# A change to a kernel

A Trainium2 kernel in raw Bass. Each change is traced through the code before it is run; then its result is given, and at the end why.

## The inputs

From the reference program:

~~~python
D_MODEL = 1024
BATCH = 1
SEQ = 512
DEPTH = 2
N_MEM = 256
N_MIXERS = 2
N_GLA = (DEPTH + 1) // 2
N_CONV = DEPTH // 2
GLA_HEADS = 4
GLA_DK = 128
GLA_DV = 256
GLA_QK = GLA_HEADS * GLA_DK
GLA_V = GLA_HEADS * GLA_DV
GLA_GATE_RANK = 16
GLA_GATE_NORM = 16.0
GLA_CHUNK = 64
CONV_CH = D_MODEL
CONV_WIDTH = 31
MEM_HEADS = 4
MEM_DH = 128
MEM_W = MEM_HEADS * MEM_DH
D_FF = 2816
ALPHA = (2 * DEPTH) ** 0.25
BETA = (8 * DEPTH) ** -0.25
LN_EPS = 1e-5
RMS_EPS = 1e-6
GLA_IN = 2 * GLA_QK + 2 * GLA_V + GLA_GATE_RANK + MEM_W
GLA_OUT_IN = GLA_V + MEM_W
CONV_IN = 2 * CONV_CH + MEM_W
CONV_OUT_IN = CONV_CH + MEM_W
kernel_name = "hybrid_gla_conformer_deepnorm_memory"
_drawn_inputs = setup_inputs
def setup_inputs(seed: int = 0) -> dict:
    key = jax.random.key(seed)
    ks = jax.random.split(key, 20)
    nrm = lambda k, shape, s: jax.random.normal(k, shape, jnp.float32) * s
    return {
        "x": nrm(ks[0], (BATCH, SEQ, D_MODEL), 1.0),
        "mem": nrm(ks[1], (BATCH, N_MEM, D_MODEL), 1.0),
        "ln_g": 1.0 + nrm(ks[2], (DEPTH, 3, D_MODEL), 0.01),
        "ln_b": nrm(ks[3], (DEPTH, 3, D_MODEL), 0.01),
        "ffn1_w_gu": nrm(ks[4], (DEPTH, D_MODEL, 2 * D_FF), D_MODEL ** -0.5),
        "ffn1_w_down": nrm(ks[5], (DEPTH, D_FF, D_MODEL), BETA * D_FF ** -0.5),
        "ffn2_w_gu": nrm(ks[6], (DEPTH, D_MODEL, 2 * D_FF), D_MODEL ** -0.5),
        "ffn2_w_down": nrm(ks[7], (DEPTH, D_FF, D_MODEL), BETA * D_FF ** -0.5),
        "mem_w_kv": nrm(ks[8], (DEPTH, D_MODEL, 2 * MEM_W), D_MODEL ** -0.5),
        "gla_w_in": nrm(ks[9], (N_GLA, D_MODEL, GLA_IN), D_MODEL ** -0.5),
        "gla_w_gate2": nrm(ks[10], (N_GLA, GLA_GATE_RANK, GLA_QK), GLA_GATE_RANK ** -0.5),
        "gla_b_gate": nrm(ks[11], (N_GLA, GLA_QK), 0.01),
        "gla_g_onorm": 1.0 + nrm(ks[12], (N_GLA, GLA_DV), 0.01),
        "gla_w_out": nrm(ks[13], (N_GLA, GLA_OUT_IN, D_MODEL), BETA * GLA_OUT_IN ** -0.5),
        "conv_w_in": nrm(ks[14], (N_CONV, D_MODEL, CONV_IN), D_MODEL ** -0.5),
        "conv_w_dw": nrm(ks[15], (N_CONV, CONV_WIDTH, CONV_CH), CONV_WIDTH ** -0.5),
        "conv_b_dw": nrm(ks[16], (N_CONV, CONV_CH), 0.01),
        "conv_ln_g": 1.0 + nrm(ks[17], (N_CONV, CONV_CH), 0.01),
        "conv_ln_b": nrm(ks[18], (N_CONV, CONV_CH), 0.01),
        "conv_w_out": nrm(ks[19], (N_CONV, CONV_OUT_IN, D_MODEL), BETA * CONV_OUT_IN ** -0.5),
    }
def setup_inputs(seed=0):
    import zlib
    import numpy as np
    out = dict(_drawn_inputs(seed))
    spreads = {}
    factors = {'gla_w_gate2': 3.108,
     'gla_b_gate': 24.252,
     'gla_g_onorm': 55.629,
     'conv_b_dw': 8.0,
     'conv_ln_g': 53.668,
     'conv_ln_b': 54.165,
     'mem': 3.328,
     'mem_w_kv': 3.24}
    for name, (base, spread) in spreads.items():
        noise = np.random.default_rng([zlib.crc32(name.encode()), seed]).standard_normal(out[name].shape)
        drawn = base * np.exp(spread * noise) if base else spread * noise
        out[name] = __import__('jax').numpy.asarray(drawn.astype(out[name].dtype))
    for name, factor in factors.items():
        out[name] = (out[name] * factor).astype(out[name].dtype)
    return out
~~~

## The kernel

This version passes the check below. Parts that the changes do not touch are left out, as marked.

~~~python
from contextlib import ExitStack
import concourse.bass as bass
from concourse import mybir
ALU = mybir.AluOpType
ACT = mybir.ActivationFunctionType
F32 = mybir.dt.float32
F32R = mybir.dt.float32r
I32 = mybir.dt.int32
AX_X = mybir.AxisListType.X
P = 128
SEQ = 512
D = 1024
DK = D // P
# ... lines 14 to 18 left out
HEADS = 4
# ... lines 20 to 24 left out
PAD = WIDTH - 1
# ... lines 26 to 42 left out
FFN_N = [8, 70, 108, 168]
GLA_N, GLA_OUT_N = 46, 62
CONV_N, CONV_OUT_N = 146, 160
DIAG_N = CONV_N + 10
N_CHUNKS = 206
DOWN_K = [4, 4, 7, 7]
# ... lines 49 to 58 left out
PLAIN = 2
# ... lines 60 to 67 left out
UNIT = [0, 2, 4, 6, 8, 9, 11]
# ... lines 69 to 97 left out
def build(nc, a, out):
# ... lines 99 to 101 left out
    with ExitStack() as ctx:
        def sem(name):
            return ctx.enter_context(nc.semaphore(name))
# ... lines 105 to 114 left out
        tiny = sb("tiny", [P, 72])
# ... lines 116 to 118 left out
        ones = sb("ones", [P, P])
# ... lines 120 to 127 left out
        raw = sb("raw", [P, 2, 8, 256])
        whi = sb("whi", [P, 2, 8, 256], F32R)
        wlo = sb("wlo", [P, 2, 8, 256], F32R)
# ... lines 131 to 169 left out
        _, _, b_hi_c, _, b_lo_c = views(("conv_in3", [P, DK, PAD + SEQ], F32), ("align_c3", [P, SEQ - DK * PAD % SEQ], F32),
# ... lines 171 to 194 left out
        T_SUM = [(x11, x12, x11), (x12, x12, x22), (x22, x22, x11), (x21, x21, x22)]
# ... lines 196 to 200 left out
        rows_loaded, first_loaded, consts, gate_w_loaded = (
            sem(n) for n in ("rows_loaded", "first_loaded", "consts", "gate_w_loaded"))
        x_loaded = [sem("x_loaded0"), sem("x_loaded1")]
        mem_loaded = [sem("mem_loaded0"), sem("mem_loaded1")]
        raw_loaded = [sem("raw_loaded0"), sem("raw_loaded1")]
        hi_ready, lo_ready, w_used = sem("hi_ready"), sem("lo_ready"), sem("w_used")
        tr_done, tr_evac = sem("tr_done"), sem("tr_evac")
        mem_hi_ready, mem_ready = sem("mem_hi_ready"), sem("mem_ready")
        kv_evac, kv_stored, kv_loaded, first_hi, first_lo = (
            sem(n) for n in ("kv_evac", "kv_stored", "kv_loaded", "first_hi", "first_lo"))
        silu_done, mul_done, h_hi_done, h_done = (
            sem(n) for n in ("silu_done", "mul_done", "h_hi_done", "h_done"))
        y_even, y_evac, res_done, u0_ready, u_acc, q_acc, sq_done = (
            sem(n) for n in ("y_even", "y_evac", "res_done", "u0_ready", "u_acc", "q_acc", "sq_done"))
        shift_mm, shift_ready, stats_mm, stat_step, var_ready, rs_ready, rstd_diag, mean_mm, rstd_mm = (
            sem(n) for n in ("shift_mm", "shift_ready", "stats_mm", "stat_step", "var_ready",
                             "rs_ready", "rstd_diag", "mean_mm", "rstd_mm"))
        y_half, u_half, sq_half, q_half = (sem(n) for n in ("y_half", "u_half", "sq_half", "q_half"))
        centred, normed, affine_done, x_hi_ready, x_ready = (
            sem(n) for n in ("centred", "normed", "affine_done", "x_hi_ready", "x_ready"))
        gla_evac, z_mm, gate_act, gate_in, gate_chain, exps, prods = (
            sem(n) for n in ("gla_evac", "z_mm", "gate_act", "gate_in", "gate_chain",
                             "exps", "prods"))
        scores_mm, max_done, neg_max_done, p_exp, inv_done, p_norm, pt_mm, pt_evac, mo_mm, mo_hi_done, mo_done = (
            sem(n) for n in ("scores_mm", "max_done", "neg_max_done", "p_exp", "inv_done", "p_norm",
                             "pt_mm", "pt_evac", "mo_mm", "mo_hi_done", "mo_done"))
        kdt_mm, kdt_evac, att_mm, att_evac, ds_mm, state_done, o_mm, o_read, ss_done = (
            sem(n) for n in ("kdt_mm", "kdt_evac", "att_mm", "att_evac", "ds_mm", "state_done",
                             "o_mm", "o_read", "ss_done"))
        reset_done, att_clear, tap_init = sem("reset_done"), sem("att_clear"), sem("tap_init")
        rms_mm, rms_var, rms_rs, rms_diag, rms_bcast, y_scaled, y_ready, y_hi_done, y_done, gla_masks = (
            sem(n) for n in ("rms_mm", "rms_var", "rms_rs", "rms_diag", "rms_bcast", "y_scaled",
                             "y_ready", "y_hi_done", "y_done", "gla_masks"))
        diag_built, diag_stored = sem("diag_built"), sem("diag_stored")
        diag_loaded = [sem("diag_loaded0"), sem("diag_loaded1")]
        early_loaded, early_hi_done, early_done, early_stored = (
            sem(n) for n in ("early_loaded", "early_hi_done", "early_done", "early_stored"))
        conv_lo_loaded = [sem("conv_lo_loaded0"), sem("conv_lo_loaded1")]
        w_sum, ex_hi_ready, ex_lo_ready, part_mm, part_done, t_sum, t_hi_ready, t_ready = (
            sem(n) for n in ("w_sum", "ex_hi_ready", "ex_lo_ready", "part_mm", "part_done", "t_sum", "t_hi_ready", "t_ready"))
        conv_evac, glu_done, taps_done, conv_pad, tap_split, cin_hi_done, cin_done = (
# ... lines 242 to 248 stand in the diff
            def load(n, s, src, free=None):
                if not isinstance(n, int) or n >= 2:
                    if free is None:
                        sp.wait_ge(lo_ready, n - 1)
                    else:
                        sp.wait_ge(hi_ready, free)
                sp.dma_start(raw[:, s, 0:src.shape[1], 0:src.shape[2]], src).then_inc(raw_loaded[s], 16)
            def cols(w, c0, width=256):
                return w[:, :, bass.ds(c0, width)]
            def ffn(f):
# ... lines 259 to 261 left out
                n0 = FFN_N[f]
# ... lines 263 to 269 left out
                else:
# ... lines 271 to 279 left out
                    if f < 3:
# ... lines 281 to 283 left out
                        sp.wait_ge(x_ready, x_base((LN_GLA_OUT, LN_FFN[1])[f - 1]) + DK)
# ... lines 285 to 294 left out
                def down_loads(p, cs):
                    for c in cs:
                        k, kc = sum(DOWN_K[:c]), DOWN_K[c]
# ... lines 298 to 305 left out
            def diagonals(g):
                kc = TAPS_K[g]
                sp.wait_ge(w_used, DIAG_N + g - 1)
                for half, to in enumerate((whi, wlo)):
# ... lines 310 to 334 left out
            mem = a["mem"][0].rearrange("(b p) d -> p b d", p=P)
            w0 = a["mem_w_kv"][0].rearrange("(k p) n -> p k n", p=P)
            for i in range(2):
                half = slice(4 * i, 4 * i + 4)
# ... lines 339 to 345 stand in the diff
                    i = n - 5
                    sp.dma_start(xin[:, :, i * 512:(i + 1) * 512], x_rows[:, :, i * 512:(i + 1) * 512]).then_inc(x_loaded[i], 16)
            load_parameters()
            ffn(0)
# ... lines 350 to 355 left out
            sp.wait_ge(x_ready, x_base(LN_FFN[0]) + DK)
# ... lines 357 to 366 left out
            def conv_load(j, free=None):
# ... lines 368 to 370 left out
                if free is None:
                    sp.wait_ge(lo_ready, n + j - 1)
                else:
                    sp.wait_ge(hi_ready, free)
                c = CONV_BLOCK[j]
                for g in range(2):
                    sp.dma_start(raw[:, j % 2, :, g * P:(g + 1) * P],
                                 cols(w, g * D + c * P, P)).then_inc(raw_loaded[j % 2], 16)
            for j in range(4):
                conv_load(j)
            sp.wait_ge(x_ready, x_base(LN_FFN[2]) + DK)
# ... lines 382 to 384 left out
            for j in range(3, 10):
                sp.wait_ge(w_used, n + j - 1)
                for g in range(2):
                    col = 2 * D + 256 * (j - 4) + P * g if CONV_BLOCK[j] is None else g * D + CONV_BLOCK[j] * P
                    sp.dma_start(wlo[:, j % 2, :, g * P:(g + 1) * P].bitcast(F32),
# ... lines 390 to 399 left out
            for name, tiles in (("ln_g", gain), ("ln_b", offset)):
                for j in range(2):
                    row = a[name][DEPTH - 1, 2, 512 * j:512 * j + 512]
                    sp.dma_start(tiles[j], row.partition_broadcast(P)).then_inc(gain_loaded, 16)
# ... lines 404 to 413 left out
        def _(pool):
            def split_lo(n, s, kc=8, width=256, after_dve=False):
                pool.wait_ge(hi_ready, n + 1)
                if after_dve:
                    pool.wait_ge(lo_ready, n)
                nc.gpsimd.tensor_tensor(wlo[:, s, 0:kc, 0:width], raw[:, s, 0:kc, 0:width],
                                        whi[:, s, 0:kc, 0:width].bitcast(F32), ALU.subtract).then_inc(lo_ready, 1)
            def spare_lo_parts(ln, n0):
                to = a_spare(ln)
                for i in range(2):
                    pool.wait_ge(hi_ready, n0 + 4 + i + 1)
                    pool.wait_ge(lo_ready, n0 + 4 + i)
                    nc.gpsimd.tensor_tensor(to[:, 1, A_K * i:A_K * i + A_K, :], raw[:, i, 0:A_K, :],
                                            to[:, 0, A_K * i:A_K * i + A_K, :].bitcast(F32), ALU.subtract).then_inc(lo_ready, 1)
            def lo_of(base, ks, tok, lo, hi):
                for k in ks:
                    pool.wait_ge(x_hi_ready, base + k + 1)
                    if base:
                        pool.wait_ge(affine_done, base - DK + k + 1)
                    nc.gpsimd.tensor_tensor(lo[:, k, tok], u[:, k, tok], hi[:, k, tok].bitcast(F32),
                                            ALU.subtract).then_inc(x_ready, 1)
            def rsqrt(ln, h):
                part = slice(blocks(ln, h)[0], blocks(ln, h)[-1] + 1)
                pool.wait_ge(var_ready, UNIT[ln] + h + 1)
                nc.gpsimd.tensor_tensor(rs[:, part], var[:, part], minus_half[:, part], ALU.pow).then_inc(rs_ready, 1)
# ... lines 439 to 443 left out
            def weight_sums(f, i, s):
                q = summed(f, i, s)
                pool.wait_ge(raw_loaded[s], 16 * (FFN_N[f] // 2 + (3 if f == 3 else 1) + i))
# ... lines 447 to 463 left out
            nc.gpsimd.memset(ones[:, :], 1.0).then_inc(consts, 1)
            nc.gpsimd.memset(ident[:, :], 0.0).then_inc(consts, 1)
            pool.wait_ge(consts, 2)
            nc.gpsimd.affine_select(out=ident[:, :], in_=ident[:, :], compare_op=ALU.not_equal, fill=1.0,
                                    base=0, pattern=[[-1, P]], channel_multiplier=1).then_inc(consts, 1)
# ... lines 469 to 471 left out
            nc.gpsimd.tensor_tensor(w_tap_lo[:, :], w_dw[:, PE_C * WIDTH:(PE_C + 2) * WIDTH], w_tap_hi[:, :].bitcast(F32),
                                    ALU.subtract).then_inc(tap_split, 1)
# ... lines 474 to 485 left out
            for i in range(PLAIN):
                diagonal(i)
            pool.wait_ge(t_ready, 4)
            for i in range(PLAIN, FK // 2):
# ... lines 490 to 497 left out
            nc.gpsimd.affine_select(out=m, in_=m, compare_op=ALU.is_ge, fill=0.0, base=0,
# ... lines 499 to 501 left out
            for s in range(2):
                pool.wait_ge(hi_ready, GLA_N + 2 + s + 1)
                pool.wait_ge(lo_ready, GLA_N + 2 + s)
                nc.gpsimd.tensor_tensor(whi[:, s, 0:4, RANK:2 * RANK], raw[:, s, 0:4, 0:RANK],
                                        whi[:, s, 0:4, 0:RANK].bitcast(F32), ALU.subtract).then_inc(lo_ready, 1)
            split_lo(GLA_N + 5, 1, after_dve=True)
            with pool.Fori(1, 5) as i:
                split_lo(GLA_N + 4 + 2 * i, 0)
                split_lo(GLA_N + 5 + 2 * i, 1)
            split_lo(GLA_N + 14, 0)
            split_lo(GLA_N + 15, 1)
            pool.wait_ge(rms_var, 1)
            nc.gpsimd.tensor_tensor(rms_r, rms_v, minus_half, ALU.pow).then_inc(rms_rs, 1)
            split_lo(GLA_OUT_N, 0, A_K)
            split_lo(GLA_OUT_N + 1, 1, A_K)
            split_lo(GLA_OUT_N + 3, 1, B_K, after_dve=True)
            spare_lo_parts(LN_GLA_OUT, GLA_OUT_N)
            split_lo(GLA_OUT_N + 7, 1, B_K, after_dve=True)
            norm(LN_GLA_OUT)
            all_weight_sums(1)
            norm(LN_FFN[1])
            all_weight_sums(2)
            norm(LN_FFN[2])
            nc.gpsimd.memset(conv_in[:, :, 0:PAD], 0.0).then_inc(conv_pad, 1)
# ... lines 526 to 532 stand in the diff
            split_lo(CONV_OUT_N + 7, 1, B_K, after_dve=True)
            norm(LN_CONV_OUT)
            all_weight_sums(3)
            rsqrt(LN_FFN[3], 0)
            rsqrt(LN_FFN[3], 1)
        @block.scalar
        def _(act):
            def split_hi(turn, s, kc=8, width=256, late=False, used=None):
                n = 2 * turn + s
                if isinstance(n, int) and n >= N_CHUNKS:
                    return
                if not isinstance(n, int) or n >= 2:
                    act.wait_ge(w_used, n - 1 if used is None else used)
                loads = turn + 1 if not isinstance(turn, int) or n < DIAG_N else turn + 3
                if late:
                    loads = turn + 3
                elif isinstance(n, int) and CONV_N <= n < DIAG_N:
                    loads += sum(c is not None for c in CONV_BLOCK[s:n - CONV_N + 1:2])
                act.wait_ge(raw_loaded[s], 16 * loads)
                nc.scalar.copy(whi[:, s, 0:kc, 0:width], raw[:, s, 0:kc, 0:width]).then_inc(hi_ready, 1)
            def extra_hi(f, i, s):
                q = summed(f, i, s)
                act.wait_ge(w_sum, 4 * q + 4)
                nc.scalar.copy(ex_hi[s][:, 2], s4).then_inc(ex_hi_ready, 1)
                nc.scalar.copy(ex_hi[s][:, 0:2], s12[s][:, :, :, :]).then_inc(ex_hi_ready, 1)
            def next_hi(f, i, s):
                last = isinstance(i, int) and i == FK // 2 - 1
                if not isinstance(i, int) or PLAIN <= i + 1 < FK // 2:
                    act.wait_ge(w_sum, 4 * summed(f, i + 1, s) + 4)
                split_hi(FFN_N[f] // 2 + i + 1, s, DOWN_K[s] if last else 8, late=f == 3)
            def h_hi_parts(f, ks):
                for k in ks:
                    nc.scalar.copy(h_hi[:, k, :], hid[:, k, :]).then_inc(h_hi_done, 1)
            def ffn_pair(f, i):
                by_sums = not isinstance(i, int) or i >= PLAIN
                sums_next = not isinstance(i, int) or PLAIN <= i + 1 < FK // 2
                act.wait_ge(w_used, FFN_N[f] + 2 * i + 1)
# ... lines 570 to 572 left out
                if by_sums:
                    for n, b in enumerate((0, 3, 2, 1)):
                        tok = slice(n % 2 * HALF, n % 2 * HALF + HALF)
                        nc.scalar.activation(act_out[n // 2][:, tok], bank[b][:, tok], ACT.Silu).then_inc(silu_done, 1)
                else:
                    for t in range(2):
                        nc.scalar.activation(act_out[t], bank[t][:, :], ACT.Silu).then_inc(silu_done, 1)
# ... lines 580 to 584 left out
                act.wait_ge(w_used, FFN_N[f] + 2 * i + 2)
# ... lines 586 to 588 left out
                if isinstance(i, int) and i == 0:
                    if f == 0:
                        act.wait_ge(kv_stored, 64)
                    for j, (to, _, _) in enumerate(T_SUM):
                        act.wait_ge(t_sum, 4 * f + j + 1)
                        nc.scalar.copy(t_hi[:, j], to).then_inc(t_hi_ready, 1)
                if f in (1, 2) and (not isinstance(i, int) or 0 < i <= EARLY):
                    act.wait_ge(early_loaded, 16 * (EARLY * (f - 1) + i))
                    nc.scalar.copy(early_hi[:, :, :], early_raw[:, :, :]).then_inc(early_hi_done, 1)
# ... lines 598 to 619 left out
            def spare_split_hi(f):
                n = FFN_N[f] + FK + 14
                act.wait_ge(res_done, RES_BASE[LN_FFN[f]] + RES_PER * DK)
                act.wait_ge(raw_loaded[0], 16 * (n // 2 + 1 if f < 3 else n // 2 + 3))
                nc.scalar.copy(spare_hi[:, 0:DOWN_K[2], :], raw[:, 0, 0:DOWN_K[2], :]).then_inc(hi_ready, 1)
# ... lines 625 to 642 left out
            def out_proj(ln, n0):
# ... lines 644 to 646 left out
                for i in range(2):
                    act.wait_ge(raw_loaded[i], 16 * (t0 + 3 if n0 < DIAG_N else t0 + 5))
                    nc.scalar.copy(a_spare(ln)[:, 0, A_K * i:A_K * i + A_K, :], raw[:, i, 0:A_K, :]).then_inc(hi_ready, 1)
# ... lines 650 to 655 left out
            def affine(ln, h, ks, hi, g_row, b_row, func=ACT.Identity):
                tok, done = tokens(ln, h), DK * (UNIT[ln] + h)
                def rounded(k):
                    act.wait_ge(affine_done, done + k + 1)
                    nc.scalar.copy(hi[:, k, tok], u[:, k, tok]).then_inc(x_hi_ready, 1)
                for k in ks:
                    act.wait_ge(normed, done + k + 1)
# ... lines 663 to 688 left out
            def ffn(f):
# ... lines 690 to 696 left out
                if f < 3:
                    norm(LN_FFN[f], (FFN_N[f] + FK) // 2 + 8)
# ... lines 699 to 714 left out
            def probs_back(m, h):
# ... lines 716 to 718 left out
                if g:
                    act.wait_ge(mo_mm, g)
                nc.scalar.copy(probs_t[:, 0, :], bank[6][:, :]).then_inc(pt_evac, 1)
                if m == 1:
                    act.wait_ge(pt_mm, 2 * g + 2)
                    nc.scalar.copy(probs_t[:, 1, :], bank[7][:, :]).then_inc(pt_evac, 1)
            def mo_hi_copy(m, h):
                g = HEADS * m + h
                act.wait_ge(mo_mm, g + 1)
                nc.scalar.copy(mo_hi_of[m][:, h, :], bank[7][:, :]).then_inc(mo_hi_done, 1)
            def x_part(k0):
                for k in range(k0, k0 + 4):
                    act.wait_ge(tr_done, 1 + DK + k)
                    nc.scalar.copy(u[:, k, :], bank[4 + k % 4][:, :]).then_inc(tr_evac, 1)
                    act.wait_ge(tr_evac, 1 + k)
                    nc.scalar.copy(xhi[:, k, :], u[:, k, :]).then_inc(x_hi_ready, 1)
            for k in range(DK):
                act.wait_ge(tr_done, 1 + k)
                nc.scalar.copy(mem_hi[:, k, :], bank[4 + k % 4][:, 0:NMEM]).then_inc(mem_hi_ready, 1)
                if k == 3:
                    act.wait_ge(first_loaded, 16)
                    for i in (0, 2):
                        nc.scalar.copy(whi[:, 0, i:i + 2, :], raw[:, 0, i:i + 2, :]).then_inc(first_hi, 1)
# ... lines 742 to 748 stand in the diff
                for t in range(2):
                    c = n % 4
                    to = kv_t[:, n // 4, 2 * c + t, :] if c < 2 else kv_v[:, n // 4, t, (c - 2) * 256:(c - 1) * 256]
                    nc.scalar.copy(to, bank[2 * (n % 2) + t][:, 0:NMEM]).then_inc(kv_evac, 1)
                if n in (4, 5):
                    x_part(4 * (n - 4))
                if n == 6:
                    act.wait_ge(tr_done, 2 * DK + 1)
                    nc.scalar.copy(prm[:, :], bank[4][:, 0:ROWS]).then_inc(tr_evac, 1)
                    act.wait_ge(tr_done, 2 * DK + 2)
                    nc.scalar.copy(w_dw[:, :], bank[5][:, 0:DK * WIDTH]).then_inc(tr_evac, 1)
                    act.wait_ge(tr_evac, DK + 2)
                    nc.scalar.copy(w_tap_hi[:, :], w_dw[:, PE_C * WIDTH:(PE_C + 2) * WIDTH]).then_inc(tap_split, 1)
# ... lines 762 to 771 left out
            def step(j, kc=8, width=256):
                act.wait_ge(w_used, GLA_N + j + 1)
                split_hi(t0 + (j + 2) // 2, j % 2, kc, width)
# ... lines 775 to 795 left out
            def to_sbuf(dst, b):
                nc.scalar.copy(dst, bank[b][:, :]).then_inc(gla_evac, 1)
# ... lines 798 to 830 left out
            def kd_evac(h):
                act.wait_ge(kdt_mm, h + 1)
                nc.scalar.copy(bk[:, h, :], bank[4][:, :]).then_inc(kdt_evac, 1)
            def r_evac(j):
                act.wait_ge(w_used, GLA_N + 12 + j + 1)
                for t in range(2):
                    nc.scalar.activation(r_act(2 * j + t), bank[R_BANK[j][t]][:, :], ACT.Silu).then_inc(gla_evac, 1)
            kd_evac(0)
            mo_hi_copy(0, 3)
            for h in range(HEADS):
# ... lines 841 to 844 left out
                for e, tmp in ((0, exp_a), (1, exp_b)):
                    b = bank[e][:, :]
                    act.wait_ge(o_mm, 2 * h + e + 1)
                    nc.scalar.copy(u[:, 2 * h + e, :], b).then_inc(o_read, 1)
# ... lines 849 to 853 left out
            for k in range(8):
# ... lines 855 to 860 left out
                nc.scalar.copy(y_hi[:, k, :], u[:, k, :]).then_inc(y_hi_done, 1)
# ... lines 862 to 868 left out
            def gated(j):
                n, b = GLU_EVAC.index(2 * (j + 1)), 2 * (j % 2)
                act.wait_ge(w_used, CONV_N + j + 1)
                nc.scalar.copy(conv_in[:, GLU_BLOCK[n], PAD:PAD + SEQ], bank[b][:, :]).then_inc(conv_evac, 1)
# ... lines 873 to 880 left out
            for c in range(2):
                conv_step(4 + c)
                for t in range(2):
                    nc.scalar.copy(qm_c[:, 2 * c + t, :], bank[2 * c + t][:, :]).then_inc(conv_evac, 1)
# ... lines 885 to 888 left out
            act.wait_ge(x_ready, x_base(LN_FFN[2]) + DK)
# ... lines 890 to 899 left out
            for t in range(2):
                act.wait_ge(glu_done, 4 + t + 1)
                nc.scalar.copy(cin_hi[:, t, :], conv_in[:, PE_C + t, :]).then_inc(cin_hi_done, 1)
            normalise(1, 1)
            act.sem_inc(hi_ready, len(TAPS_K))
# ... lines 905 to 916 left out
            split_hi(CONV_OUT_N // 2, 0, A_K)
            probs_back(1, 3)
            mo_hi_copy(1, 3)
            squares(LN_CONV, 2)
# ... lines 921 to 929 stand in the diff
            ln = LN_FFN[3]
            def last_affine(h, *ks):
                affine(ln, h, ks, None, ROW_G + LN_ROW[ln] * DK, ROW_B + LN_ROW[ln] * DK)
            half_squares(ln, 0, range(6, DK))
            last_affine(0, 0, 1, 2, 3, 4)
            half_squares(ln, 1, range(6, DK))
            last_affine(0, 5, 6, 7)
            for i in range(4):
                act.wait_ge(fin_mm, i + 1)
                nc.scalar.copy(out_pairs[:, 2 * i:2 * i + 2, 0:2 * P],
                               bank[FIN_BANK[i]][:, :].rearrange("p (k r) -> p k r", k=2)).then_inc(fin_act, 1)
        @block.vector
        def _(dve):
            def split_lo(n, s, kc=8, width=256):
                dve.wait_ge(hi_ready, n + 1)
                if not isinstance(n, int) or n:
                    dve.wait_ge(lo_ready, n)
                nc.vector.tensor_tensor(wlo[:, s, 0:kc, 0:width], raw[:, s, 0:kc, 0:width],
                                        whi[:, s, 0:kc, 0:width].bitcast(F32), ALU.subtract).then_inc(lo_ready, 1)
            def extra_lo(f, i, s):
                q = summed(f, i, s)
                dve.wait_ge(ex_hi_ready, 2 * q + 1)
                nc.vector.tensor_tensor(ex_lo[s][:, 2], s4, ex_hi[s][:, 2].bitcast(F32), ALU.subtract).then_inc(ex_lo_ready, 1)
# ... lines 953 to 966 stand in the diff
            def x_sums_lo(f):
                for j, (to, _, _) in enumerate(T_SUM):
                    dve.wait_ge(t_hi_ready, 4 * f + j + 1)
                    nc.vector.tensor_tensor(t_lo[:, j], to, t_hi[:, j].bitcast(F32), ALU.subtract).then_inc(t_ready, 1)
            def h_lo_parts(f, ks):
                for k in ks:
                    dve.wait_ge(h_hi_done, FK * f + k + 1)
# ... lines 974 to 985 stand in the diff
                    dve.wait_ge(w_used, FFN_N[f] + 2 * i + 2)
                    dve.wait_ge(silu_done, gated_by(f, i) + t + 1)
# ... lines 988 to 993 stand in the diff
                r6, r3 = bank[b + 2][:, 0:HALF], bank[b + 3][:, HALF:SEQ]
                dve.wait_ge(part_mm, 4 * q + step + 1)
                if step == 0:
                    nc.vector.tensor_scalar(r6, r1, -1.0, None, ALU.mult).then_inc(part_done, 1)
                elif step == 1:
                    nc.vector.tensor_copy(p5_copy[:, :], r5).then_inc(part_done, 1)
                elif step == 2:
                    dve.wait_ge(part_done, 4 * q + 2)
                    nc.vector.scalar_tensor_tensor(out=r3, in0=r6, scalar=-1.0, in1=p5_copy[:, :], op0=ALU.mult,
                                                   op1=ALU.subtract).then_inc(part_done, 1)
                else:
                    nc.vector.tensor_tensor(r5, r6, p5_copy[:, :], ALU.add).then_inc(part_done, 1)
            def summed_pair(f, i):
# ... lines 1007 to 1015 stand in the diff
                    nc.vector.tensor_tensor(early_lo[:, :, :], early_raw[:, :, :], early_hi[:, :, :].bitcast(F32),
# ... lines 1017 to 1023 stand in the diff
                if last:
# ... lines 1025 to 1030 stand in the diff
                    dve.wait_ge(silu_done, gated_by(f, i) + m + 1)
                    nc.vector.tensor_tensor(hid[:, bass.ds(2 * i + m // 2, 1), tok],
                                            act_out[m // 2][:, tok].rearrange("p (a s) -> p a s", a=1),
                                            bank[b][:, tok].rearrange("p (a s) -> p a s", a=1), ALU.mult).then_inc(mul_done, 1)
            def blk(x, d):
# ... lines 1036 to 1051 left out
            def take_shift(ln):
                dve.wait_ge(y_evac, Y_BASE[ln] + 1)
                dve.wait_ge(shift_ready, ln + 1)
                nc.vector.tensor_tensor(u[:, 0, :], u[:, 0, :], shift, ALU.subtract).then_inc(u0_ready, 1)
            def scaled_x(ln, d):
# ... lines 1057 to 1060 left out
                else:
                    nc.vector.scalar_tensor_tensor(out=u[:, d, :], in0=src[:, d, :], scalar=ALPHA, in1=shift,
                                                   op0=ALU.mult, op1=ALU.subtract).then_inc(res_done, 1)
# ... lines 1064 to 1066 left out
            def residual_pair(ln, p, n_used, coef, banks, between=None, scaled=()):
                for t in range(2):
                    d = 2 * p + t
                    if t == 1 and between is not None:
                        split_lo(*between)
# ... lines 1072 to 1174 left out
            def statistics(ln, h):
                unit, bs = UNIT[ln] + h, blocks(ln, h)
                part, c0, nb = slice(bs[0], bs[-1] + 1), 2 * bs[0], len(bs)
# ... lines 1178 to 1206 left out
            def c_low(ks):
                for k in ks:
                    dve.wait_ge(x_hi_ready, x_base(LN_CONV, 0) + k + 1)
                    dve.wait_ge(affine_done, x_base(LN_CONV, 0) - DK + k + 1)
                    nc.vector.tensor_tensor(c_lo[:, k, :], u[:, k, :], c_hi[:, k, :].bitcast(F32),
                                            ALU.subtract).then_inc(x_ready, 1)
            def norm(ln, h):
                unit, tok, bs = UNIT[ln] + h, tokens(ln, h), blocks(ln, h)
                part = slice(bs[0], bs[-1] + 1)
# ... lines 1216 to 1227 left out
                nc.vector.tensor_tensor(
                    diag_rstd[:, tok].rearrange("p (b c) -> p b c", b=n),
                    ident[:, :].rearrange("p (a c) -> p a c", a=1).to_broadcast([P, n, P]),
                    rs[:, part].rearrange("p (b a) -> p b a", a=1).to_broadcast([P, n, P]), ALU.mult).then_inc(rstd_diag, 1)
# ... lines 1232 to 1242 left out
            def ffn(f):
                for i in range(PLAIN):
                    plain_pair(f, i)
                dve.wait_ge(mul_done, gated_by(f, PLAIN))
# ... lines 1247 to 1273 left out
            def probs_back(m, h):
# ... lines 1275 to 1277 left out
                if g:
                    dve.wait_ge(mo_mm, g)
                nc.vector.tensor_copy(probs_t[:, 1, :], bank[7][:, :]).then_inc(pt_evac, 1)
            def mo_lo_part(m, h):
                dve.wait_ge(mo_hi_done, HEADS * m + h + 1)
                nc.vector.tensor_tensor(mo_lo_of[m][:, h, :], bank[7][:, :], mo_hi_of[m][:, h, :].bitcast(F32),
                                        ALU.subtract).then_inc(mo_done, 1)
            def mem_low(ks):
                for k in ks:
                    dve.wait_ge(mem_hi_ready, k + 1)
                    nc.vector.tensor_tensor(mem_lo[:, k, :], bank[4 + k % 4][:, 0:NMEM], mem_hi[:, k, :].bitcast(F32),
                                            ALU.subtract).then_inc(mem_ready, 1)
            mem_low(range(4))
            for i in (0, 2):
                dve.wait_ge(first_hi, i // 2 + 1)
                nc.vector.tensor_tensor(wlo[:, 0, i:i + 2, :], raw[:, 0, i:i + 2, :], whi[:, 0, i:i + 2, :].bitcast(F32),
                                        ALU.subtract).then_inc(first_lo, 1)
            mem_low(range(4, 6))
            dve.wait_ge(hi_ready, 1)
# ... lines 1297 to 1303 stand in the diff
            nc.vector.memset(reset, 1.0).then_inc(reset_done, 1)
            dve.wait_ge(reset_done, 1)
            nc.vector.memset(reset[:, 0:SEQ:CHUNK], 0.0).then_inc(gate_chain, 1)
            def gates():
                for h in range(HEADS):
# ... lines 1309 to 1311 left out
                for h in range(HEADS):
                    dve.wait_ge(gate_in, h + 1)
                    dve.wait_ge(gate_act, 2 * HEADS + h + 1)
                    nc.vector.scalar_tensor_tensor(out=gate_exp[h], in0=bk[:, h, :], scalar=0.0, in1=gate_exp[h],
                                                   op0=ALU.min, op1=ALU.subtract).then_inc(gate_chain, 1)
# ... lines 1317 to 1319 left out
            def decayed(h):
# ... lines 1321 to 1326 left out
                nc.vector.tensor_tensor(gate_t.rearrange("p (c s) -> p c s", s=CHUNK),
                                        b_h[:, :, CHUNK - 1:CHUNK].to_broadcast([P, NCH, CHUNK]), b_h,
                                        ALU.subtract).then_inc(prods, 1)
# ... lines 1330 to 1338 left out
            split_lo(GLA_N + 4, 0)
# ... lines 1340 to 1513 left out
        def _(pe):
# ... lines 1515 to 1578 left out
            def fed_half(ln, h, s, banks):
                tok, base = tokens(ln, h), x_base(ln, h)
                for k in range(DK + 1):
                    if k < DK:
                        pe.wait_ge(x_hi_ready, base + k + 1)
# ... lines 1584 to 1587 left out
                    if k:
                        pe.wait_ge(x_ready, base + k)
# ... lines 1590 to 1595 left out
            def first_chunks(ln, n, banks0, banks1):
                if HALVED[ln] == 4:
                    pe.wait_ge(y_half, half_no(ln, 1, 5) + 1)
                for h in range(2):
                    pe.wait_ge(lo_ready, n + 1)
# ... lines 1601 to 1603 left out
                    else:
                        pe.wait_ge(lo_ready, n + 2)
                        pe.wait_ge(y_half, half_no(ln, 1, 7) + 1)
                    for k in range(DK):
                        for t, b in enumerate(banks1):
                            last = mm3_half(h, bank[b], whi[:, 1], wlo[:, 1], k, t, xhi, xlo, k, h == 0 and k == 0, k == DK - 1)
# ... lines 1610 to 1613 left out
            def plain_pair(f, i, between=None):
                n = FFN_N[f] + 2 * i
# ... lines 1616 to 1630 left out
            def seven_products(f, i, g):
# ... lines 1632 to 1634 left out
                def weight(rows, cols):
                    return whi[:, g, rows, cols], wlo[:, g, rows, cols]
                def weight_sum(j):
                    return ex_hi[g][:, j], ex_lo[g][:, j]
                def x(rows, tok):
                    return xhi[:, rows, tok], xlo[:, rows, tok]
                def x_sum(j):
                    return t_hi[:, j], t_lo[:, j]
# ... lines 1643 to 1654 stand in the diff
                product(r3, *weight_sum(2), *x(low, late))
                pe.wait_ge(part_done, 4 * q + 4)
                product(r6, *weight(low, right), *x_sum(3)).then_inc(w_used, 1)
            def down_pair(f, p):
                ln, n = LN_FFN[f], FFN_N[f] + FK + 4 * p
                k0 = 0
                for c, kc in enumerate(DOWN_K):
                    pe.wait_ge(lo_ready, n + c + 1)
# ... lines 1663 to 1666 left out
                    elif c == 0 and p == 1:
                        pe.wait_ge(mul_done, PER_FFN * (f + 1))
                    for t in range(2):
# ... lines 1670 to 1674 left out
                        elif c == len(DOWN_K) - 1:
                            last.then_inc(y_even, 1)
                    k0 += kc
            def down_halves(f):
                ln, n = LN_FFN[f], FFN_N[f] + FK + 12
                def part(h, c):
                    k0 = sum(DOWN_K[:c])
                    w_hi, w_lo = (spare_hi, spare_lo) if c == 2 else (whi[:, c % 2], wlo[:, c % 2])
                    pe.wait_ge(lo_ready, n + c + 1)
                    if c == 0:
                        pe.wait_ge(y_evac, Y_BASE[ln] + (4 if h else 2))
                    for t in range(2):
                        for k in range(k0, k0 + DOWN_K[c]):
# ... lines 1688 to 1693 left out
                        elif c == 3:
# ... lines 1695 to 1703 left out
            def shift_sum(ln, b=4):
                pe.wait_ge(y_evac, Y_BASE[ln] + 1)
                nc.tensor.matmul(bank[b][:, :], ones[:, :], u[:, 0, :], start=True, stop=True).then_inc(shift_mm, 1)
# ... lines 1707 to 1719 left out
            def out_a(ln, n0, p, m, mo_hi, mo_lo, ts=(0, 1)):
                pe.wait_ge(lo_ready, n0 + p + 1)
# ... lines 1722 to 1727 left out
            def out_b(ln, n0, p, y_h, y_l, base):
                pe.wait_ge(lo_ready, n0 + 2 + p + 1)
                if p == 0 and base is not None:
                    by_halves(0, (0, 1), y_h, y_l, base, False).then_inc(w_used, 1)
# ... lines 1732 to 1741 left out
            def out_halves(ln, n0, mo_hi, mo_lo, y_h, y_l):
                spare = a_spare(ln)
                for h in range(2):
                    for p in range(2):
                        pe.wait_ge(lo_ready, n0 + 7 + p)
# ... lines 1747 to 1789 left out
            def outputs(m, h):
# ... lines 1791 to 1797 left out
                last.then_inc(mo_mm, 1)
            def keep_busy(count):
                for _ in range(count):
                    nc.tensor.matmul(bank[0][:, 0:P], ones[:, :], ones[:, :], start=True, stop=True)
# ... lines 1802 to 1824 left out
            def parameters():
                pe.wait_ge(rows_loaded, 16 * 8)
                pe.wait_ge(tr_evac, 5)
                nc.tensor.transpose(bank[4][:, 0:ROWS], rows_in[:, :], ident[0:ROWS, 0:ROWS]).then_inc(tr_done, 1)
                pe.wait_ge(tr_evac, 6)
                for k in range(DK):
                    last = nc.tensor.transpose(bank[5][:, k * WIDTH:(k + 1) * WIDTH], dw_in[:, k * P:(k + 1) * P],
                                               ident[0:WIDTH, 0:WIDTH])
# ... lines 1833 to 1841 stand in the diff
                        if n == 0:
                            pe.wait_ge(mem_ready, k + 1)
                            if k < 4 and k % 2 == 0:
# ... lines 1845 to 1850 stand in the diff
                    for j in range(MB):
                        to, rows = bank[2 * (n % 2) + j][:, 0:256], slice(j * P, (j + 1) * P)
                        for k in range(DK):
                            nc.tensor.matmul(to, mem_hi[:, k, rows], whi[:, n % 2, k, :], start=(k == 0), stop=False)
                            nc.tensor.matmul(to, mem_hi[:, k, rows], wlo[:, n % 2, k, :], start=False, stop=False)
                            last = nc.tensor.matmul(to, mem_lo[:, k, rows], whi[:, n % 2, k, :], start=False, stop=(k == DK - 1))
# ... lines 1857 to 1874 left out
            def values(j):
                pe.wait_ge(lo_ready, n0 + 4 + j + 1)
                for b in range(TB):
                    to = bank[2 * (j % 2) + b // 2][:, (b % 2) * 256:(b % 2) * 256 + 256]
                    tok = slice(b * P, (b + 1) * P)
                    for k in range(DK):
                        nc.tensor.matmul(to, xhi[:, k, tok], whi[:, j % 2, k, :], start=(k == 0), stop=False, skip_group_check=True)
                        nc.tensor.matmul(to, xhi[:, k, tok], wlo[:, j % 2, k, :], start=False, stop=False, skip_group_check=True)
                        last = nc.tensor.matmul(to, xlo[:, k, tok], whi[:, j % 2, k, :], start=False, stop=(k == DK - 1),
                                                skip_group_check=True)
                last.then_inc(w_used, 1)
            def gates_of_r(first, count):
                for i in range(first, first + count):
                    j, k = divmod(i, DK)
                    if k == 0:
                        pe.wait_ge(lo_ready, n0 + 12 + j + 1)
# ... lines 1891 to 1898 left out
            def low_rank():
                for s in range(2):
                    pe.wait_ge(lo_ready, n0 + 2 + s + 1)
# ... lines 1902 to 2118 left out
~~~

## The check

Each version is built for the chip and then run in the instruction-level simulator with its race detector on. The run must end, and the outputs must be finite and agree with the reference within bounds. A version can fail by a data race, a semaphore race, a deadlock, NaN or inf, wrong values, a read of memory that it has not written, or a refusal by the build. The simulator fills memory that was never written with NaN and refuses most reads of bytes that still belong to an earlier tile. The race detector takes semaphore waits and drains, with what follows from them, as order. Queue order serves between TensorE's matmuls and transposes, except in the row-tile case below; on another engine it does not order a compute instruction's write after an earlier compute instruction's read, whatever the distance. It also counts as data races, when nothing orders them, two engines on one PSUM bank and 32-partition quadrant, reads included; two matmuls from different row tiles of one tiling mode into one bank and quadrant; and two Pool instructions in which different Q7 cores both read or both write the same 16 partitions, the cores being counted from each operand's start partition. A wait on an engine's compute instruction covers its earlier compute instructions. Most reads of SBUF or PSUM bytes last written under another tensor's name are refused, padding included.

## Change 1, to the kernel above

~~~diff
--- before.py
+++ after.py
@@ -242,7 +242,10 @@
             sem(n) for n in ("conv_evac", "glu_done", "taps_done", "conv_pad", "tap_split",
                              "cin_hi_done", "cin_done"))
         fin_mm, fin_act, fin_dve, out_stored = (sem(n) for n in ("fin_mm", "fin_act", "fin_dve", "out_stored"))
-        gain_loaded, fin_rows, rows_centred = (sem(n) for n in ("gain_loaded", "fin_rows", "rows_centred"))
+        gain_loaded, fin_rows, rows_centred, b_hi_done = (
+            sem(n) for n in ("gain_loaded", "fin_rows", "rows_centred", "b_hi_done"))
+        half_ready = sem("half_ready")
+        second_loaded, second_hi, second_lo = (sem(n) for n in ("second_loaded", "second_hi", "second_lo"))
         block = ctx.enter_context(nc.Block())
         @block.sync
         def _(sp):
@@ -339,7 +342,9 @@
                 sp.dma_start(mem_in[:, :, i * 512:(i + 1) * 512], mem[:, :, i * 512:(i + 1) * 512]).then_inc(mem_loaded[i], 16)
                 sp.dma_start(raw[:, 0, half, :], w0[:, half, 0:256]).then_inc(raw_loaded[0] if i else first_loaded, 16)
             x_rows = a["x"][0].rearrange("(b p) d -> p b d", p=P)
-            for n in range(1, 8):
+            sp.dma_start(raw[:, 1, 0:4, :], w0[:, 0:4, 256:512]).then_inc(second_loaded, 16)
+            sp.dma_start(raw[:, 1, 4:8, :], w0[:, 4:8, 256:512]).then_inc(raw_loaded[1], 16)
+            for n in range(2, 8):
                 w = a["mem_w_kv"][n // 4].rearrange("(k p) n -> p k n", p=P)
                 load(KV_N + n, n % 2, cols(w, n % 4 * 256))
                 if n in (5, 6):
@@ -526,7 +531,10 @@
             rsqrt(LN_CONV, 0)
             pool.wait_ge(rstd_diag, UNIT[LN_CONV] + 1)
             split_lo(CONV_OUT_N + 2, 0, B_K, after_dve=True)
-            pool.wait_ge(hi_ready, CONV_OUT_N + 4)
+            pool.wait_ge(raw_loaded[1], 16 * (CONV_OUT_N // 2 + 4))
+            pool.wait_ge(mo_mm, 2 * HEADS)
+            nc.gpsimd.tensor_copy(b_hi_c[:, :, :], raw[:, 1, :, :]).then_inc(b_hi_done, 1)
+            pool.wait_ge(b_hi_done, 1)
             pool.wait_ge(w_used, DIAG_N + len(TAPS_K))
             nc.gpsimd.tensor_tensor(b_lo_c[:, :, :], raw[:, 1, :, :], b_hi_c[:, :, :].bitcast(F32), ALU.subtract).then_inc(lo_ready, 1)
             spare_lo_parts(LN_CONV_OUT, CONV_OUT_N)
@@ -742,7 +750,10 @@
                 if k == 5:
                     act.wait_ge(raw_loaded[0], 16)
                     nc.scalar.copy(whi[:, 0, 4:8, :], raw[:, 0, 4:8, :]).then_inc(hi_ready, 1)
-            split_hi(0, 1)
+            act.wait_ge(second_loaded, 16)
+            nc.scalar.copy(whi[:, 1, 0:4, :], raw[:, 1, 0:4, :]).then_inc(second_hi, 1)
+            act.wait_ge(raw_loaded[1], 16)
+            nc.scalar.copy(whi[:, 1, 4:8, :], raw[:, 1, 4:8, :]).then_inc(hi_ready, 1)
             for n in range(8):
                 act.wait_ge(w_used, n + 1)
                 split_hi(n // 2 + 1, n % 2)
@@ -921,9 +932,8 @@
             split_hi(CONV_OUT_N // 2, 1, A_K)
             squares(LN_CONV, 3)
             split_hi(CONV_OUT_N // 2 + 1, 0, B_K)
-            act.wait_ge(raw_loaded[1], 16 * (CONV_OUT_N // 2 + 4))
-            act.wait_ge(mo_mm, 2 * HEADS)
-            nc.scalar.copy(b_hi_c[:, :, :], raw[:, 1, :, :]).then_inc(hi_ready, 1)
+            act.sem_inc(hi_ready, 1)
+            nc.scalar.activation(tiny[:, 68:69], ones[:, 0:1], ACT.Silu)
             affine(LN_CONV, 0, range(DK), c_hi, ROW_CG, ROW_CB, ACT.Silu)
             out_proj(LN_CONV_OUT, CONV_OUT_N)
             ffn(3)
@@ -953,14 +963,11 @@
                 dve.wait_ge(ex_hi_ready, 2 * q + 2)
                 nc.vector.tensor_tensor(ex_lo[s][:, 0:2], s12[s][:, :, :, :], ex_hi[s][:, 0:2].bitcast(F32),
                                         ALU.subtract).then_inc(ex_lo_ready, 1)
-            def x_sums(f):
+            def x_sums(f, js):
                 base = x_base((None, LN_GLA_OUT, LN_FFN[1], LN_CONV_OUT)[f]) if f else 0
-                for j, (to, plus, minus) in enumerate(T_SUM):
-                    if f:
-                        dve.wait_ge(x_hi_ready, base + (DK if j else DK // 2))
-                        dve.wait_ge(x_ready, base + (0, DK // 2, DK, DK)[j])
-                    else:
-                        dve.wait_ge(x_ready, DK)
+                dve.wait_ge(x_ready, base + DK)
+                for j in js:
+                    to, plus, minus = T_SUM[j]
                     if j:
                         dve.wait_ge(t_sum, 4 * f + j)
                     nc.vector.tensor_tensor(to, plus, minus, ALU.subtract).then_inc(t_sum, 1)
@@ -974,12 +981,16 @@
                     nc.vector.tensor_tensor(h_lo[:, k, :], hid[:, k, :], h_hi[:, k, :].bitcast(F32), ALU.subtract).then_inc(h_done, 1)
             def plain_pair(f, i):
                 if i == 0:
-                    x_sums(f)
+                    x_sums(f, (0, 1))
                 else:
                     x_sums_lo(f)
                 split_lo(FFN_N[f] + 2 * i + 2, 0)
+                if i == 0:
+                    x_sums(f, (2, 3))
                 if i + 1 == PLAIN:
                     extra_lo(f, i + 1, 0)
+                    if f == 0:
+                        dve.sem_inc(half_ready, 1)
                 if f + i == 0:
                     dve.wait_ge(kv_stored, 64)
                 for t in range(2):
@@ -988,6 +999,15 @@
                     nc.vector.tensor_tensor(hid[:, 2 * i + t, :], act_out[t], bank[UP_BANKS[i][t]][:, :], ALU.mult).then_inc(mul_done, 1)
                 if i + 1 < PLAIN:
                     split_lo(FFN_N[f] + 2 * i + 3, 1)
+            def half_lo(n, s, part):
+                ks = slice(4 * part, 4 * part + 4)
+                dve.wait_ge(hi_ready, n + 1)
+                dve.wait_ge(lo_ready, n)
+                done = nc.vector.tensor_tensor(wlo[:, s, ks, :], raw[:, s, ks, :], whi[:, s, ks, :].bitcast(F32), ALU.subtract)
+                if part:
+                    done.then_inc(lo_ready, 1)
+                else:
+                    done.then_inc(half_ready, 1)
             def combine(f, i, g, step):
                 q, b = summed(f, i, g), 4 * g
                 r1, r5 = bank[b][:, 0:HALF], bank[b + 1][:, HALF:SEQ]
@@ -1007,9 +1027,15 @@
                 n, last = FFN_N[f] + 2 * i, isinstance(i, int)
                 for step in range(3):
                     combine(f, i, 0, step)
-                split_lo(n + 1, 1)
-                combine(f, i, 0, 3)
-                extra_lo(f, i, 1)
+                if f == 0:
+                    half_lo(n + 1, 1, 0)
+                    combine(f, i, 0, 3)
+                    extra_lo(f, i, 1)
+                    half_lo(n + 1, 1, 1)
+                else:
+                    split_lo(n + 1, 1)
+                    combine(f, i, 0, 3)
+                    extra_lo(f, i, 1)
                 if f in (1, 2):
                     dve.wait_ge(early_hi_done, EARLY * (f - 1) - 1 + i)
                     dve.wait_ge(early_stored, 16 * (EARLY * (f - 1) - 1 + i))
@@ -1017,7 +1043,10 @@
                                             ALU.subtract).then_inc(early_done, 1)
                 for step in range(3):
                     combine(f, i, 1, step)
-                split_lo(n + 2, 0, DOWN_K[0] if last else 8)
+                if f == 0 and not last:
+                    half_lo(n + 2, 0, 0)
+                else:
+                    split_lo(n + 2, 0, DOWN_K[0] if last else 8)
                 if last:
                     h_lo_parts(f, range(2))
                 combine(f, i, 1, 3)
@@ -1025,6 +1054,8 @@
                     h_lo_parts(f, range(2, KEPT))
                 else:
                     extra_lo(f, i + 1, 0)
+                    if f == 0:
+                        half_lo(n + 2, 0, 1)
                 dve.wait_ge(w_used, n + 2)
                 for m, b in enumerate((4, 7, 6, 5)):
                     tok = slice(m % 2 * HALF, m % 2 * HALF + HALF)
@@ -1297,7 +1328,13 @@
             nc.vector.tensor_tensor(wlo[:, 0, 4:8, :], raw[:, 0, 4:8, :], whi[:, 0, 4:8, :].bitcast(F32),
                                     ALU.subtract).then_inc(lo_ready, 1)
             mem_low(range(6, 8))
-            for n in range(1, 10):
+            dve.wait_ge(second_hi, 1)
+            nc.vector.tensor_tensor(wlo[:, 1, 0:4, :], raw[:, 1, 0:4, :], whi[:, 1, 0:4, :].bitcast(F32),
+                                    ALU.subtract).then_inc(second_lo, 1)
+            dve.wait_ge(hi_ready, 2)
+            nc.vector.tensor_tensor(wlo[:, 1, 4:8, :], raw[:, 1, 4:8, :], whi[:, 1, 4:8, :].bitcast(F32),
+                                    ALU.subtract).then_inc(lo_ready, 1)
+            for n in range(2, 10):
                 split_lo(n, n % 2)
             ffn(0)
             dve.wait_ge(x_ready, x_base(LN_FFN[0]) + DK)
@@ -1643,12 +1680,16 @@
                 top, low, left, right = slice(0, 4), slice(4, 8), slice(0, P), slice(P, 2 * P)
                 early, late = slice(0, HALF), slice(HALF, SEQ)
                 pe.wait_ge(mul_done if g else silu_done, gated_by(f, i))
-                pe.wait_ge(lo_ready, FFN_N[f] + 2 * i + g + 1)
+                if f:
+                    pe.wait_ge(lo_ready, FFN_N[f] + 2 * i + g + 1)
+                else:
+                    pe.wait_ge(half_ready, q + 1)
                 product(r1, *weight(top, left), *x(top, early), True).then_inc(part_mm, 1)
                 pe.wait_ge(ex_lo_ready, 2 * q + 2)
                 product(r5, *weight_sum(0), *x_sum(0), True).then_inc(part_mm, 1)
                 pe.wait_ge(part_done, 4 * q + 1)
                 product(r6, *weight_sum(1), *x_sum(2)).then_inc(part_mm, 1)
+                pe.wait_ge(lo_ready, FFN_N[f] + 2 * i + g + 1)
                 product(r1, *weight(low, left), *x(low, early))
                 pe.wait_ge(part_done, 4 * q + 3)
                 product(r6, *weight(top, right), *x_sum(1)).then_inc(part_mm, 1)
@@ -1833,9 +1874,8 @@
                 last.then_inc(tr_done, 1)
             keep_busy(2)
             for n in range(8):
-                if n:
+                if n >= 2:
                     pe.wait_ge(lo_ready, n + 1)
-                if n >= 2:
                     pe.wait_ge(kv_evac, 2 * (n - 1))
                 if n % 4 < 2:
                     for k in range(DK):
@@ -1845,6 +1885,10 @@
                                 pe.wait_ge(first_lo, k // 2 + 1)
                             elif k == 4:
                                 pe.wait_ge(lo_ready, 1)
+                        elif n == 1 and k == 0:
+                            pe.wait_ge(second_lo, 1)
+                        elif n == 1 and k == 4:
+                            pe.wait_ge(lo_ready, 2)
                         for t in range(2):
                             last = mm3(bank[2 * (n % 2) + t][:, 0:NMEM], n % 2, k, t, mem_hi[:, k, :], mem_lo[:, k, :], k == 0, k == DK - 1)
                 else:
~~~

### Trace

1. The diff, hunk by hunk.
 - Semaphores b_hi_done, half_ready, second_loaded, second_hi and second_lo are added.
 - SP: chunk 1 of the memory weights loads as two DMAs into raw[:, 1], and the loop starts at 2.
 - Pool: b_hi_c is now written by Pool, guarded by raw_loaded[1], mo_mm and b_hi_done.
 - ACT: chunk 1 is split into halves. Near the end, the b_hi_c copy becomes act.sem_inc(hi_ready, 1) plus a Silu into tiny[:, 68:69].
 - DVE: x_sums takes js and waits for all of x_ready. plain_pair issues it in two parts and adds dve.sem_inc(half_ready, 1). half_lo is new and used in summed_pair for f == 0. Chunk 1 low parts come in halves.
 - PE: seven_products waits half_ready for f == 0 and lo_ready before the low rows. Chunk 1 waits second_lo at k = 0 and lo_ready 2 at k = 4.

2. Chunk 1 loads. Does raw_loaded[1] keep its count? The DMA on rows 0:4 increments second_loaded by 16, and the one on rows 4:8 increments raw_loaded[1] by 16. That equals the single increment of the old load(1), and n < 2 had no wait there. Load 3 waits lo_ready >= 2. That increment follows DVE's wait hi_ready 2, and ACT waited for both DMAs before it. The refill of raw[:, 1] is therefore ordered after both loads and after all four reads. Each DMA has its own semaphore, so partial increments cannot mix. Closed.

3. Chunk 1 on ACT, DVE and PE. ACT: second_hi = 1 after rows 0:4, then hi_ready = 2 after rows 4:8. DVE: wait second_hi 1, write wlo rows 0:4, second_lo = 1; wait hi_ready 2, write rows 4:8, lo_ready = 2. split_lo then resumes at n = 2 with wait lo_ready 2. PE at n = 1: k = 0 waits second_lo 1, k = 4 waits lo_ready 2. Rows 0..3 and 4..7 are each covered, whi included through DVE's waits. The elif pairs with "if n == 0:", so n = 1 reaches it. PE no longer waits lo_ready at the top for n = 1 and needs only mem_hi and mem_lo, for which n = 0 waited mem_ready up to 8. Banks 2 and 3 for n = 1 had no kv_evac wait before either, being the first products there. Chunk 2 keeps both waits, lo_ready 3 and kv_evac 2.

4. x_sums. Is dropping the x_hi_ready wait safe for the in-place write of the x quadrants? In lo_of, Pool waits x_hi_ready base + k + 1 before each x_ready increment. x_ready base + DK thus implies x_hi_ready base + DK, and all Pool reads of u are done. For f = 0 the wait is x_ready DK, as before. The j chain remains: j = 2 waits t_sum 4f + 2, although split_lo now stands between.

5. Can the new order in plain_pair(f, 0) deadlock? DVE runs sums 0 and 1, then split_lo(FFN_N + 2, 0), which needs hi_ready FFN_N + 3, then sums 2 and 3. ACT waits for t_sum only after "act.wait_ge(w_used, FFN_N[f] + 2 * i + 2)". If the slot-0 next_hi stood after the t_sum loop, there would be a cycle at j = 2. Its line is among those left out (570-572, 580-584). The old order had DVE run all four sums before split_lo, so the old code does not decide it. The printed structure has three gaps, all before the t_sum loop, and the slot-0 copy needs only w_used + 1. No printed line shows a cycle.

6. half_ready counts. f = 0, n = 8 + 2i. plain_pair(1) does split_lo(12, 0), extra_lo(0, 2, 0), then sem_inc: half_ready = 1. PE for i = 2, g = 0 has q = 0 and waits 1. summed_pair(2) does half_lo(13, 1, 0): 2, and PE q = 1 waits 2. half_lo(14, 0, 0): 3, and PE q = 2 (i = 3, g = 0) waits 3. A middle pair, i = 6: q = 8 waits 9, q = 9 waits 10. The last, i = 10, makes one half on slot 1: total 1 + 9 + 8 = 18, and q = 17 waits 18. All match.

7. Data behind half_ready. Part 0 is rows 0:4. PE reads weight(top, left), weight_sum(0) after ex_lo_ready, and weight_sum(1), all before the new lo_ready wait. weight(low, left) and later reads follow lo_ready n + g + 1. Each half waits hi_ready n + 1, so the whole of whi is written. Overwriting wlo slot 0 for chunk 14 needs hi_ready 15, which needs w_used 13, so chunk 12 is finished. Closed.

8. Deadlock in summed_pair with f = 0? For g = 0, steps 0..2 need part_mm 1..3, and the fourth product needs lo_ready n + 1, completed by half_lo(n, 0, 1) one trip earlier or by split_lo(12). combine 3 then frees w_used n + 1. For g = 1, lo_ready n + 2 comes from half_lo(n + 1, 1, 1), issued before combine(f, i, 1, 0). extra_lo(f, i, 1) now precedes that second half, and it needs the weight sums of chunk n + 1, already in raw. half_lo(n + 2, 0, 0) needs hi_ready n + 3, hence w_used n + 1, already given by combine 3 of g = 0. No cycle.

9. dve.sem_inc(half_ready, 1): is split_lo(12, 0) complete when PE sees 1? The increment is a separate instruction after extra_lo, not attached to the subtraction. The Trainium skill (PSUM page) warns that an increment on a trailing sequencer instruction can fire after dispatch, before completion. On the chip this is a doubt for wlo[:, 0] rows 0:4. The stated check counts a wait on an engine's instruction as covering its earlier ones, and sem_inc stands after split_lo on DVE. Under that rule PE's wait covers the write. The doubt remains as a risk.

10. act.sem_inc(hi_ready, 1) has the same shape: it follows split_hi(CONV_OUT_N // 2 + 1, 0, B_K). Pool's split_lo(CONV_OUT_N + 2, 0) waits hi_ready CONV_OUT_N + 3, met by the copy if increments land in program order, and by the sem_inc only if it overtakes. Both come from ACT, and the total CONV_OUT_N + 4 is unchanged, so spare_lo_parts at + 5 still fits.

11. b_hi_c on Pool. Writer: tensor_copy from SBUF raw to SBUF b_hi_c, legal for Pool. raw_loaded[1] at 16 * (CONV_OUT_N // 2 + 4) and mo_mm 8 move along with it. The Pool read in the subtraction waits b_hi_done 1, and lo_ready comes after it, so PE readers are covered. ACT's earlier squares feed DVE's statistics, and Pool waits rstd_diag, which follows them. The region's older tenants are in views left out; no printed access conflicts.

12. The Silu on ones[:, 0:1] writes column 68 of a 72-wide tiny, in range. ones was filled by Pool at the start, and consts is long past. Nothing printed reads column 68; the layout of tiny is left out.

13. Weighing. Counts, halves and orders agree. The riskiest new access is PE's first read of wlo[:, 0, 0:4] at q = 0, closed by pe.wait_ge(half_ready, 1) on DVE's sem_inc, placed after split_lo(12, 0). If that increment does not cover the write, a data race comes first there. The slot-0 hi copy of step 5 is the lesser doubt. The forecast is a pass.

Verdict before the run: it passes the check (chance of passing: 66 in 100).

### Result

The version failed with a data race.

~~~text
RaceCondition: Single-core race (core 0)
READ(wlo) without proper synchronization with prior op WRITE(wlo) which is DVE instruction #34, but this READ is only synchronized with DVE instructions through #33.
Prior Instruction I-3382 : DVE TensorTensor wait:S[lo_ready]>=12 out=[dt.float32r@wlo_set:[[4096, 128], [1, 2048]]] in=[dt.float32@raw_set:[[4096, 128], [1, 2048]], dt.float32@whi_set:[[4096, 128], [1, 2048]]] op=AluOpType.subtract  update:S[lo_ready]++1
Current Instruction I-7373 :  PE Matmult out=[dt.float32@bank0_set:[[512, 128], [1, 256]]] in=[dt.float32r@xhi_set:[[4096, 128], [1, 256]], dt.float32r@wlo_set:[[4096, 128], [1, 128]]] start_tensor_calc=False stop_tensor_calc=False tile_size=(128, 128) tile_position=(0, 0) 
~~~

## Trying a fix

Step 9. DVE #34, waiting lo_ready>=12, is split_lo(12, 0); PE's read is the first r1 product at q = 0. dve.sem_inc(half_ready, 1) carries DVE only through #33. The increment needs a wait for lo_ready 13 first; step 10's act.sem_inc has the same slip.

~~~diff
--- before.py
+++ after.py
@@ -933,4 +933,5 @@
             squares(LN_CONV, 3)
             split_hi(CONV_OUT_N // 2 + 1, 0, B_K)
+            act.wait_ge(hi_ready, CONV_OUT_N + 3)
             act.sem_inc(hi_ready, 1)
             nc.scalar.activation(tiny[:, 68:69], ones[:, 0:1], ACT.Silu)
@@ -991,4 +992,5 @@
                     extra_lo(f, i + 1, 0)
                     if f == 0:
+                        dve.wait_ge(lo_ready, FFN_N[f] + 2 * i + 3)
                         dve.sem_inc(half_ready, 1)
                 if f + i == 0:
~~~

Chunk 12's subtraction brings lo_ready to 13, so the DVE wait is met by earlier work and hands its completion to half_ready. The ACT wait for 163 is met by the copy of chunk 162, so Pool cannot be released early. No count changes and no cycle arises. The main risk is a fault hidden so far, likely around Pool's write of b_hi_c or the Silu into tiny, whose neighbours are left out. Chance of passing: 80 in 100.

The patched version passed the check.

The pass confirms that the wait for `lo_ready` 13 closes the race, in the check; the patched version was not run on a chip. It cures the fault and keeps the change. DVE's and ACT's later instructions are now issued only once the awaited work is done. The ACT hunk was not tested alone. The older `act.sem_inc(hi_ready, len(TAPS_K))` has the same shape, and what protects it is likely in left-out lines.

## Why change 1 failed

Before the change, PE waited for `lo_ready` 13, the increment attached to the subtraction itself. By that page a chip could read stale `wlo`; how often was not measured.

The trace in hindsight. Step 9 found the exact place, "The increment is a separate instruction after extra_lo, not attached to the subtraction", and then closed it wrongly. It stretched "A wait on an engine's compute instruction covers its earlier compute instructions" to a sequencer instruction, which is not engine work. The absence of any DVE wait for `lo_ready` 13 before the increment showed the race before the run. Step 13 named this race and forecast a pass all the same.

Step 10 repeats the error: "if increments land in program order" was assumed. In the failing version `act.sem_inc(hi_ready, 1)` can overtake the copy before it, so Pool's wait for `CONV_OUT_N + 3` could be met by the wrong increment. The patched version orders the two with a wait; no run tested that place alone.

Step 6 has the right `half_ready` counts, and step 7's reasoning on later chunks holds, but its "Closed" does not cover chunk 12 at q = 0.

To carry over. When a change replaces a completion increment by a standalone `sem_inc`, check that the issuing engine first drains, or waits for a semaphore that implies the producer's completion, directly or through another engine. The consumer may instead wait for that completion itself. Without one of these, engine work issued before the `sem_inc` is not covered by it.
